# A change to a kernel

A Trainium2 kernel in Tile. Each change is traced through the code before it is run; then its result is given, and at the end why.

## The inputs

From the reference program:

~~~python
D_MODEL = 1024
BATCH = 1
SEQ = 1024
DEPTH = 1
CONV_WIDTH = D_MODEL
CONV_K = 3
HEAD_DIM = 64
N_Q_HEADS = 8
N_KV_HEADS = 2
GQA_GROUP = N_Q_HEADS // N_KV_HEADS
WINDOW = 128
BLOCK = WINDOW
ROPE_THETA = 10000.0
Q_WIDTH = N_Q_HEADS * HEAD_DIM
KV_WIDTH = N_KV_HEADS * HEAD_DIM
D_FF = 2816
FFN_CONV_K = 3
EPS = 1e-5
IN_SIZES = (CONV_WIDTH, CONV_WIDTH, CONV_WIDTH, Q_WIDTH, KV_WIDTH, KV_WIDTH, D_MODEL, D_MODEL)
IN_WIDTH = sum(IN_SIZES)
IN_SPLITS = tuple(int(c) for c in np.cumsum(IN_SIZES)[:-1])
kernel_name = "hybrid_shortconv_swa_sinks_convffn"
_drawn_inputs = setup_inputs
def setup_inputs(seed: int = 0) -> dict:
    key = jax.random.key(seed)
    ks = jax.random.split(key, 20)
    f32 = jnp.float32
    def nrm(k, shape, scale):
        return jax.random.normal(k, shape, f32) * scale
    x = jax.random.normal(ks[0], (BATCH, SEQ, D_MODEL), f32)
    positions = jnp.broadcast_to(jnp.arange(SEQ, dtype=jnp.int32), (BATCH, SEQ))
    return {
        "x": x,
        "positions": positions,
        "norm_mix_w": 1.0 + nrm(ks[1], (DEPTH, D_MODEL), 0.02),
        "w_in": nrm(ks[2], (DEPTH, D_MODEL, IN_WIDTH), D_MODEL ** -0.5),
        "b_in": nrm(ks[3], (DEPTH, IN_WIDTH), 0.02),
        "conv_mix_w": nrm(ks[4], (DEPTH, CONV_K, CONV_WIDTH), CONV_K ** -0.5),
        "w_conv_out": nrm(ks[5], (DEPTH, CONV_WIDTH, D_MODEL), CONV_WIDTH ** -0.5),
        "w_attn_out": nrm(ks[6], (DEPTH, Q_WIDTH, D_MODEL), Q_WIDTH ** -0.5),
        "b_attn_out": nrm(ks[7], (DEPTH, D_MODEL), 0.02),
        "sinks": nrm(ks[8], (DEPTH, N_Q_HEADS), 1.0),
        "w_mix_out": nrm(ks[9], (DEPTH, D_MODEL, D_MODEL), D_MODEL ** -0.5),
        "norm_ffn_w": 1.0 + nrm(ks[10], (DEPTH, D_MODEL), 0.02),
        "w_ffn_up": nrm(ks[11], (DEPTH, D_MODEL, 2 * D_FF), D_MODEL ** -0.5),
        "ffn_conv_w": nrm(ks[12], (DEPTH, FFN_CONV_K, D_FF), FFN_CONV_K ** -0.5),
        "ffn_conv_b": nrm(ks[13], (DEPTH, D_FF), 0.02),
        "w_ffn_down": nrm(ks[14], (DEPTH, D_FF, D_MODEL), D_FF ** -0.5),
        "norm_final_w": 1.0 + nrm(ks[15], (D_MODEL,), 0.02),
    }
def setup_inputs(seed=0):
    import zlib
    import numpy as np
    out = dict(_drawn_inputs(seed))
    spreads = {}
    factors = {'norm_mix_w': 2.783,
     'b_attn_out': 44.096,
     'sinks': 64.0,
     'norm_ffn_w': 12.652,
     'ffn_conv_b': 17.574,
     'norm_final_w': 8.172,
     'b_in': 3.464}
    for name, (base, spread) in spreads.items():
        noise = np.random.default_rng([zlib.crc32(name.encode()), seed]).standard_normal(out[name].shape)
        drawn = base * np.exp(spread * noise) if base else spread * noise
        out[name] = __import__('jax').numpy.asarray(drawn.astype(out[name].dtype))
    for name, factor in factors.items():
        out[name] = (out[name] * factor).astype(out[name].dtype)
    return out
~~~

## The kernel

This version passes the check below. Parts that the changes do not touch are left out, as marked.

~~~python
from contextlib import ExitStack
import numpy as np
import concourse.bass as bass
import concourse.tile as tile
from concourse import mybir
from concourse._compat import with_exitstack
F32 = mybir.dt.float32
F32R = mybir.dt.float32r
I32 = mybir.dt.int32
AF = mybir.ActivationFunctionType
ALU = mybir.AluOpType
P = 128
D = 1024
T = 1024
KC = D // P
NT = T // P
DFF = 2816
NF = DFF // P
NG = NF // 2
HD = 64
WIN = 128
EPS = 1e-5
N_ACT = 16
N_TMP = 2
N_WARM = (16, 2, 5)
SCALE = HD ** -0.5
MAGIC = 12582912.0
TWO_PI = 6.283185307179586
NEG = -3.0e38
COL_BIN = 0
COL_CW = COL_BIN + 46
COL_BAO = COL_CW + 24
COL_FW = COL_BAO + 8
COL_FB = COL_FW + 3 * NF
COL_SINK = COL_FB + NF
N_COL = COL_SINK + 8
CST_ID = 0
CST_FREQ = 128
CST_MASK = CST_FREQ + 32
N_CST = CST_MASK + 512
U_Q, U_K, U_V = 0, 4, 5
U_C, U_X, U_B = 6, 14, 22
U_GC, U_GA = 30, 38
def pieces_of_inv_two_pi(n):
    from fractions import Fraction
    rest = 1 / (2 * Fraction(314159265358979323846264338327950288419716939937510, 10 ** 50))
    out = []
    for _ in range(n):
        e = 0
        while rest * Fraction(2) ** e < 2 ** 11:
            e += 1
        k = int(rest * Fraction(2) ** e)
        out.append(float(Fraction(k) / Fraction(2) ** e))
        rest -= Fraction(k) / Fraction(2) ** e
    return out
@with_exitstack
def hybrid_kernel(ctx, tc, x, pos, cst, pcol, norms, w_in, w_ao, w_co, w_mix, w_up, w_down, out):
    nc = tc.nc
    const = ctx.enter_context(tc.tile_pool(name="const", bufs=1))
    small = ctx.enter_context(tc.tile_pool(name="small", bufs=3))
    actp = ctx.enter_context(tc.tile_pool(name="actp", bufs=N_ACT))
    tmpp = ctx.enter_context(tc.tile_pool(name="tmpp", bufs=N_TMP))
    rawp = ctx.enter_context(tc.tile_pool(name="rawp", bufs=2))
    dram = ctx.enter_context(tc.tile_pool(name="dram", bufs=1, space=bass.MemoryType.DRAM))
    psum = tc.alloc_tile_pool(name="psum", bufs=4, space=bass.MemoryType.PSUM)
    midp = tc.alloc_tile_pool(name="midp", bufs=2)
    wp = tc.alloc_tile_pool(name="wp", bufs=3)
    big = tc.alloc_tile_pool(name="big", bufs=1, side="right")
    def act(name, dt=F32, shape=(P, T)):
        return actp.tile(list(shape), dt, name=name, tag="act")
    def tmp(name, dt=F32, shape=(P, T)):
        return tmpp.tile(list(shape), dt, name=name, tag="tmp")
    def mid(name, dt=F32, shape=(P, 4, T)):
        return midp.tile(list(shape), dt, name=name, tag="mid")
    def ps(name, shape=(P, T)):
        return psum.tile(list(shape), F32, name=name, tag="mm")
    cst_sb = const.tile([P, N_CST], F32, name="cst_sb")
    pcol_sb = const.tile([P, N_COL], F32, name="pcol_sb")
    ident = cst_sb[:, CST_ID:CST_ID + P]
    masks = [cst_sb[:, CST_MASK + 256 * i:CST_MASK + 256 * (i + 1)] for i in range(2)]
    eps = const.tile([P, 1], F32, name="eps")
    def pc(i):
        return pcol_sb[:, i:i + 1]
    def norm_weights(i):
        wb = act(f"nw{i}")
        tc.keep_in_program_order(nc.scalar.dma_start(wb, norms[i:i + 1, :].broadcast_to([P, D])))
        return wb
    def load_unit(src, name):
        raw = rawp.tile([P, 1024], F32, name=f"raw_{name}", tag="raw")
        nc.sync.dma_start(raw, src)
        return raw
    def split_unit(raw, name, spare=False, eng=None):
        if spare:
            hi, lo = act(f"wh_{name}", F32R), act(f"wl_{name}", F32R)
        else:
            hl = wp.tile([P, 2, 1024], F32R, name=f"w_{name}", tag="w")
            hi, lo = hl[:, 0], hl[:, 1]
        split(raw, hi, lo, eng)
        return hi, lo
    def unit(src, name, spare=False):
        return split_unit(load_unit(src, name), name, spare)
    def split(src, hi, lo, eng=None):
        first = nc.scalar.copy(hi, src)
        (eng or nc.vector).tensor_sub(lo, src, hi.bitcast(F32))
        return first
    def mm3(dst, ah, al, bh, bl, first, last):
        nc.tensor.matmul(dst, ah, bh, start=first, stop=False)
        nc.tensor.matmul(dst, ah, bl, start=False, stop=False)
        nc.tensor.matmul(dst, al, bh, start=False, stop=last)
    def rstd_of(sums, name):
        st = small.tile([P, 6], F32, name=f"st_{name}", tag="st")
        if len(sums) > 1:
            nc.vector.tensor_add(st[:, 0:1], sums[0], sums[1])
            sums = [st[:, 0:1]]
        nc.scalar.activation(st[:, 2:3], sums[0], AF.Sqrt, bias=eps, scale=1.0 / D)
        nc.vector.tensor_scalar(st[:, 1:2], sums[0], 1.0 / D, EPS, op0=ALU.mult, op1=ALU.add)
        nc.vector.reciprocal(st[:, 3:4], st[:, 2:3])
        nc.vector.scalar_tensor_tensor(st[:, 4:5], st[:, 3:4], st[:, 1:2], st[:, 3:4], op0=ALU.mult, op1=ALU.mult)
        nc.vector.tensor_scalar(st[:, 4:5], st[:, 4:5], -0.5, 1.5, op0=ALU.mult, op1=ALU.add)
        nc.vector.tensor_mul(st[:, 5:6], st[:, 3:4], st[:, 4:5])
        return st[:, 5:6]
    def square_sum(xt, junk, name):
        ss = small.tile([P, 1], F32, name=f"ss_{name}", tag="ss", bufs=4)
        nc.scalar.activation(junk, xt, AF.Square, accum_out=ss)
        return ss
    def norm_rows(xt, wb, name):
        y = act(f"y_{name}")
        r = rstd_of([square_sum(xt, y, name)], name)
        nc.vector.scalar_tensor_tensor(y, xt, r, wb, op0=ALU.mult, op1=ALU.mult)
        return y
    turned = {}
    def norm_cols(y, u, t, name, step=None):
        if step is not True:
            tp = turned[name] = ps(f"tp_{name}", (P, KC, P))
            for kc in range(KC):
                nc.tensor.transpose(tp[:, kc], y[:, kc * P:(kc + 1) * P], ident)
        if step is not False:
            cols = slice(t * P, (t + 1) * P)
            split(turned[name], u[:, 0, :, cols], u[:, 1, :, cols])
    def gemm_part(acc, w, u, cols, kcs=range(KC)):
        for kc in kcs:
            f = slice(kc * P, (kc + 1) * P)
            mm3(acc[:, cols], w[0][:, f], w[1][:, f], u[:, 0, kc, cols], u[:, 1, kc, cols], kc == 0, kc == KC - 1)
    halves = [slice(h * 512, (h + 1) * 512) for h in range(2)]
    def gemm_feat(w, u, name):
        acc = ps(f"ps_{name}")
        for cols in halves:
            gemm_part(acc, w, u, cols)
        return acc
    def rope_angles():
# ... lines 151 to 155 left out
        a1r, ri, a2 = a1.bitcast(F32R), ri.bitcast(I32), ang
        yield v.tensor_copy(posf, posi)
        yield v.tensor_mul(ang, posf.unsqueeze(2).broadcast_to([P, NT, 32]),
                           cst_sb[:, CST_FREQ:CST_FREQ + 32].unsqueeze(1).broadcast_to([P, NT, 32]))
        yield v.tensor_copy(a1r, ang)
        yield v.tensor_sub(ang, ang, a1)
        yield v.tensor_scalar_mul(f, a1, c[0])
        yield v.tensor_copy(ri, f)
        yield v.tensor_copy(rr, ri)
        yield v.tensor_sub(acc, f, rr)
        v = nc.gpsimd
        for a, ci in ((a2, c[0]), (a1, c[1]), (a2, c[1]), (a1, c[2])):
            yield v.tensor_scalar_mul(f, a, ci)
            yield v.tensor_scalar_add(rr, f, MAGIC)
            yield v.tensor_scalar_sub(rr, rr, MAGIC)
            yield v.tensor_sub(f, f, rr)
            yield v.tensor_add(acc, acc, f)
        v = nc.vector
        for a, ci in ((a2, c[2]), (a1, c[3]), (a2, c[3]), (a1, c[4])):
            yield v.scalar_tensor_tensor(acc, a, ci, acc, op0=ALU.mult, op1=ALU.add)
        yield v.tensor_scalar_add(f, acc, MAGIC)
        yield v.tensor_scalar_sub(f, f, MAGIC)
        yield v.tensor_sub(ang, acc, f)
        yield v.tensor_scalar_add(acc, acc, 0.25)
        yield v.tensor_scalar_add(f, acc, MAGIC)
        yield v.tensor_scalar_sub(f, f, MAGIC)
        yield v.tensor_sub(rr, acc, f)
        for i in range(2):
            for dst, src, sign in ((cost, rr, 1), (sint, ang, 2 * i - 1)):
                nc.scalar.activation(dst[:, :, :, i], src.unsqueeze(2).broadcast_to([P, NT, 2, 32]), AF.Sin, scale=sign * TWO_PI)
        tables.extend([cost, sint])
    def turn_on(n=99):
        for _ in zip(range(n), angles):
            pass
    def rope_table(src, name):
        tp = ps(f"tp_{name}", (P, NT, P))
        for t in range(NT):
            nc.tensor.transpose(tp[:, t], src[:, t].rearrange("p a b f -> p (a b f)"), ident)
        dst = act(name)
        nc.scalar.copy(dst, tp.rearrange("p t q -> p (t q)"))
        return dst
    posi = const.tile([P, NT], I32, name="posi")
    warm = const.tile([P, 1], F32, name="warm")
    posf = const.tile([P, NT], F32, name="posf")
    u = big.tile([P, 2, KC, T], F32R, name="u1", tag="u")
    tables = []
    angles = rope_angles()
    xts, ys, early, ps_early = {}, {}, {}, {}
    zero = const.tile([P, 512], mybir.dt.bfloat16, name="zero")
    def keep_warm(n):
        z = ps("warm_up", (P, 512))
        for _ in range(n):
            nc.tensor.matmul(z, zero[:, :P], zero, start=True, stop=True)
    def load_x(t):
        xts[t] = act(f"x_{t}")
        nc.sync.dma_start(xts[t], x[t * P:(t + 1) * P, :])
    def rows_of(t):
        ys[t] = norm_rows(xts[t], wb, f"a{t}")
    def cols_of(t, step=None):
        norm_cols(ys[t], u, t, f"a{t}", step)
    def part(name, qt):
        if qt == 0:
            ps_early[name] = ps(f"ps_{name}")
        cols = slice(qt * 256, (qt + 1) * 256)
        for a, b in ((0, 0), (1, 0), (0, 1)):
            for kc in range(KC):
                f = slice(kc * P, (kc + 1) * P)
                nc.tensor.matmul(ps_early[name][:, cols], early[name][a][:, f], u[:, b, kc, cols],
                                 start=(a + b + kc) == 0, stop=b == 1 and kc == KC - 1)
    with tc.manual_schedule(engines={mybir.EngineType.PE, mybir.EngineType.Activation, mybir.EngineType.DVE, mybir.EngineType.SP, mybir.EngineType.Pool}):
        nc.vector.memset(eps, EPS)
        nc.scalar.activation(warm, eps, AF.Sqrt)
        nc.gpsimd.memset(zero, 0.0)
        keep_warm(N_WARM[0])
        load_x(0)
        nc.scalar.dma_start(posi, pos)
        nc.scalar.dma_start(cst_sb[:, CST_FREQ:CST_MASK], cst[:, CST_FREQ:CST_MASK])
        wb = act("nw0")
        nc.sync.dma_start(wb, norms[0:1, :].broadcast_to([P, D]))
        load_x(1)
        nc.sync.dma_start(cst_sb[:, :CST_FREQ], cst[:, :CST_FREQ])
# ... lines 237 to 246 left out
        keep_warm(N_WARM[1])
        cols_of(0, True)
        early["k"] = split_unit(raw_k, "k", eng=nc.gpsimd)
        turn_on(5)
        cols_of(1)
        keep_warm(N_WARM[2])
        raw_q1 = load_unit(w_in[U_Q + 1], "q1")
        load_x(5)
        load_x(6)
# ... lines 256 to 263 left out
        cols_of(2)
        early["q1"] = split_unit(raw_q1, "q1")
        rows_of(4)
        part("q0", 0)
# ... lines 268 to 291 left out
    def rope_load(acc, col, name):
        r, sw = act(f"r_{name}"), act(f"sw_{name}")
        nc.scalar.activation(r, acc, AF.Identity, bias=pc(col))
        for b in range(4):
            o = b ^ 1
            nc.gpsimd.dma_start(sw[b * 32:(b + 1) * 32], r[o * 32:(o + 1) * 32])
        return r, sw, name
    def rope(part):
        r, sw, name = part
        q = tmp(f"q_{name}")
        nc.vector.tensor_mul(q, r, cos)
        nc.vector.tensor_mul(sw, sw, sin)
        nc.vector.tensor_add(q, q, sw)
        return q
# ... lines 306 to 310 left out
    def rope_keys(part):
        k = rope(part)
        for g in range(2):
            split(k[own[g]], ks[g][own[g]], kl[own[g]])
        for g in range(2):
            nc.vector.tensor_copy(ks[g][other[g]], ks[g][own[g]].bitcast(F32))
    def rope_queries(part, c):
        q = rope(part)
        for g in range(2):
            split(q[own[g]], qs[g][own[g], c], qs[g][other[g], c])
# ... lines 321 to 334 left out
    nc.scalar.activation(vraw, pv, AF.Identity, bias=pc(COL_BIN + U_V))
# ... lines 336 to 338 left out
    w_fill, ps_fill = {}, {}
    def fill_split(f, raw):
        w_fill[f] = split_unit(raw, f"fill{f}")
    def fill_part(f, h, kcs):
        if h == 0 and kcs[0] == 0:
            ps_fill[f] = ps(f"ps_fill{f}")
        gemm_part(ps_fill[f], w_fill[f], u, halves[h], kcs)
    def fill_evict(f):
        col, alloc = fillers[f]
        filled[f] = alloc(f"fill{f}")
        return nc.scalar.activation(filled[f], ps_fill[f], AF.Identity, bias=pc(COL_BIN + col))
    class Step:
        def __init__(self, i):
            self.n, self.g = steps[i]
            self.name = f"{self.n}{self.g}"
            self.queries = slice(self.n * P, (self.n + 1) * P)
        def scores(self):
            rows, g = own[self.g], self.g
            w0 = max(0, self.n - 1) * P
            kc = slice(w0, w0 + 256)
            self.s = ps(f"s{self.name}", (P, 4, 256))
            for c in range(4):
                nc.tensor.matmul(self.s[:, c], qs[g][:, c, self.queries], ks[g][:, kc], start=True, stop=False)
                nc.tensor.matmul(self.s[:, c], qs[g][rows, c, self.queries], kl[rows, kc], start=False, stop=True)
        def maxima(self):
            self.p = tmp(f"p{self.name}", F32, (P, 4, 256))
            self.st = st = small.tile([P, 5, 4], F32, name=f"sm{self.name}", tag="sm")
            for c in range(4):
                nc.vector.tensor_tensor_reduce(
                    out=self.p[:, c], in0=self.s[:, c], in1=masks[0 if self.n == 0 else 1], scale=SCALE,
                    scalar=pc(COL_SINK + 4 * self.g + c), op0=ALU.add, op1=ALU.max, accum_out=st[:, 0, c:c + 1])
            nc.vector.tensor_scalar_mul(st[:, 1], st[:, 0], -1.0)
            nc.vector.tensor_add(st[:, 3], st[:, 1], pcol_sb[:, COL_SINK + 4 * self.g:COL_SINK + 4 * self.g + 4])
        def exps(self):
            p, st = self.p, self.st
            for c in range(4):
                nc.scalar.activation(p[:, c], p[:, c], AF.Exp, bias=st[:, 1, c:c + 1], accum_out=st[:, 2, c:c + 1])
            nc.scalar.activation(st[:, 4], st[:, 3], AF.Exp)
        def norms(self):
            p, st = self.p, self.st
            nc.vector.tensor_add(st[:, 2], st[:, 2], st[:, 4])
            nc.vector.reciprocal(st[:, 3], st[:, 2])
            nc.vector.tensor_mul(p, p, st[:, 3].unsqueeze(2).broadcast_to([P, 4, 256]))
        def turn(self):
            self.pt = pt = ps(f"pt{self.name}", (P, 2, 4, P))
            for k2 in range(2):
                for c in range(4):
                    nc.tensor.transpose(pt[:, k2, c], self.p[:, c, k2 * P:(k2 + 1) * P], ident)
        def split(self):
            self.hl = [act(f"p{x}{self.name}", F32R, (P, 2, 4, P)) for x in "hl"]
            split(self.pt, *self.hl)
        def values(self):
            n0 = max(0, self.n - 1)
            self.o = ps(f"o{self.name}", (P, 4, P))
            for i in range(4):
                nc.tensor.matmul(self.o, vs[self.g][:, n0 + i // 2], self.hl[i % 2][:, i // 2], start=i == 0, stop=i == 3)
        def rest(self):
            self.os = act(f"os{self.name}", F32, (P, 4, P))
            r = other[self.g]
            return nc.scalar.copy(self.os[r], self.o[r])
        def total(self):
            r = own[self.g]
            nc.vector.tensor_add(self.os[r], self.o[r], self.os[other[self.g]])
        def store(self):
            r = own[self.g]
            return split(self.os[r], qs[0][r, :, self.queries], qs[1][r, :, self.queries])
# ... lines 405 to 416 left out
    with tc.manual_schedule(engines={mybir.EngineType.PE, mybir.EngineType.Activation, mybir.EngineType.DVE}):
# ... lines 418 to 426 left out
        for i, step in enumerate(st):
# ... lines 428 to 453 left out
            if f + 1 in raws and h == 1:
                fill_split(f + 1, raws[f + 1])
            if i == len(st) - 3:
                raw_ao = [load_unit(w_ao[q], f"ao{q}") for q in range(2)]
            if i == len(st) - 1:
                wa = [split_unit(raw_ao[0], "ao0")]
            step.values()
        st[-1].rest()
        st[-1].total()
        after_attention = st[-1].store().ins
        wa.append(split_unit(raw_ao[1], "ao1"))
    gas = filled[:8]
    def conv_c(i):
        c = tmp(f"c{i}")
        nc.scalar.activation(c, gemm_feat(unit(w_in[U_C + i], f"c{i}"), u, f"c{i}"), AF.Identity, bias=pc(COL_BIN + U_C + i))
        return c
    def conv_x(i, c, px=None):
        if px is None:
            px = gemm_feat(unit(w_in[U_X + i], f"x{i}"), u, f"x{i}")
        nc.vector.scalar_tensor_tensor(c, px, pc(COL_BIN + U_X + i), c, op0=ALU.add, op1=ALU.mult)
        t = tmp(f"cv{i}")
        nc.vector.tensor_scalar_mul(t, c, pc(COL_CW + 2 * 8 + i))
        nc.vector.scalar_tensor_tensor(t[:, 1:], c[:, :-1], pc(COL_CW + 8 + i), t[:, 1:], op0=ALU.mult, op1=ALU.add)
        nc.vector.scalar_tensor_tensor(t[:, 2:], c[:, :-2], pc(COL_CW + i), t[:, 2:], op0=ALU.mult, op1=ALU.add)
        return t
    def conv_b(i, t, z):
        pb = gemm_feat(unit(w_in[U_B + i], f"b{i}"), u, f"b{i}")
        nc.vector.scalar_tensor_tensor(t, pb, pc(COL_BIN + U_B + i), t, op0=ALU.add, op1=ALU.mult)
        split(t, z[:, i % 2, 0], z[:, i % 2, 1])
    t_0 = conv_x(0, filled[8], ps_fill[9])
    ms = gas
    for q in range(4):
        if q > 1:
            wa.append(unit(w_ao[q], f"ao{q}"))
        for jj in range(2):
            j = 2 * q + jj
# ... lines 490 to 492 left out
            for cols in halves:
                for c in range(4):
                    f = slice((jj * 4 + c) * P, (jj * 4 + c + 1) * P)
                    mm3(ya[:, cols], wa[q][0][:, f], wa[q][1][:, f], qs[0][:, c, cols], qs[1][:, c, cols], c == 0, c == 3)
            nc.vector.scalar_tensor_tensor(ms[j], ya, pc(COL_BAO + j), gas[j], op0=ALU.add, op1=ALU.mult)
    ycs = [None] * 8
    zs = [None] * 4
    def conv_out(gr, hc):
        wc = unit(w_co[gr, hc], f"co{gr}{hc}")
        z = zs[gr]
        for jj in range(4):
            j = 4 * hc + jj
            yp = ps(f"yp{gr}{j}")
            for cols in halves:
                for k2 in range(2):
                    f = slice(k2 * 512 + jj * P, k2 * 512 + (jj + 1) * P)
                    mm3(yp[:, cols], wc[0][:, f], wc[1][:, f], z[:, k2, 0, cols], z[:, k2, 1, cols], k2 == 0, k2 == 1)
            if gr == 0:
                ycs[j] = act(f"yc{j}")
                nc.vector.tensor_copy(ycs[j], yp)
            else:
                nc.vector.tensor_add(ycs[j], yp, ycs[j])
    for gr in range(4):
        z = zs[gr] = mid(f"z{gr}", F32R, (P, 2, 2, T))
        if gr == 0:
            t = t_0
        else:
            c = conv_c(2 * gr)
            conv_out(gr - 1, 0)
# ... lines 522 to 528 left out
    def gate_conv(j):
        gs = tmp(f"gc{j}")
        nc.scalar.activation(gs, gemm_feat(unit(w_in[U_GC + j], f"gc{j}"), u, f"gc{j}"), AF.Sigmoid, bias=pc(COL_BIN + U_GC + j))
        return gs
    def merge(j, gs):
        nc.vector.tensor_mul(gs, gs, ycs[j])
        nc.vector.tensor_add(gs, gs, ms[j])
        hi, lo = act(f"mh{j}", F32R), act(f"ml{j}", F32R)
        split(gs, hi, lo)
        merged.append((hi, lo))
    def token_tile(pairs, wts, t, name):
        yp = ps(f"{name}_{t}")
        tok = slice(t * P, (t + 1) * P)
        for hc in range(2):
            dst = yp[:, hc * 512:(hc + 1) * 512]
            for k, (hi, lo) in enumerate(pairs):
                wh, wl = wts[k // 2][hc]
                f = slice((k % 2) * 512, (k % 2 + 1) * 512)
                mm3(dst, hi[:, tok], lo[:, tok], wh[:, f], wl[:, f], k == 0, k == len(pairs) - 1)
        return yp
    def token_weights(w, gr, name, spare=False):
        return [unit(w[gr, hc], f"{name}{gr}{hc}", spare) for hc in range(2)]
    x1 = [None] * NT
    def add_first(t, yp):
        if t % 4 == 0:
            x1m = mid(f"x1_{t // 4}")
            for i in range(4):
                x1[t + i] = x1m[:, i]
        xr = tmp(f"xr{t}")
        tc.keep_in_program_order(nc.sync.dma_start(xr, x[t * P:(t + 1) * P, :]))
        nc.vector.tensor_add(x1[t], yp, xr)
    def add_next(t, yp):
        nc.vector.tensor_add(x1[t], yp, x1[t])
    def token_group(pairs, w, gr, name, add):
        wts = [token_weights(w, gr, name)]
        for t in range(NT):
            add(t, token_tile(pairs, wts, t, f"{name}p{gr}"))
# ... lines 566 to 575 left out
        merge(j, gate_conv(j))
    for j in range(6, 8):
        merge(j, gate_conv(j))
    tc.keep_in_program_order(nc.scalar.activation(warm, eps, AF.Sqrt))
    token_group(merged[2:4], w_mix, 1, "mx", add_next)
    wb = norm_weights(1)
    big.release()
    blka = tc.alloc_tile_pool(name="blka", bufs=8, side="right", reuse_waits="tile")
    xsp = dram.tile([NT, P, D], F32, name="xsp")
    hsp = dram.tile([NF, P, T], F32, name="hsp")
    def blk(pool, name, dt=F32R, shape=(P, 4, 512)):
        return pool.tile(list(shape), dt, name=name, tag="blk")
    uf = {}
    bs = {}
    banks1 = []
    def bank1(name, shape=(P, 512)):
        return banks1[0].tile(list(shape), F32, name=name, tag="mm")
    def rows2(t):
        ys[t] = norm_rows(x1[t], wb, f"b{t}")
        nc.gpsimd.dma_start(xsp[t], x1[t])
    def cols2(t):
        th, cols = t // 4, slice(t % 4 * P, (t % 4 + 1) * P)
        for kh in range(2):
            if (kh, th) not in uf:
                uf[kh, th] = blk(blka, f"uf{kh}{th}", F32)
            tp = ps(f"tp_b{t}{kh}", (P, 4, P)) if t < 6 else bank1(f"tp_b{t}{kh}", (P, 4, P))
            for kc in range(4):
                nc.tensor.transpose(tp[:, kc], ys[t][:, (kh * 4 + kc) * P:(kh * 4 + kc + 1) * P], ident)
            nc.scalar.copy(uf[kh, th][:, :, cols], tp)
    def parts_of(pool, key, name):
        if key not in bs:
            bs[key] = blk(pool, f"b{name}h"), blk(pool, f"b{name}l")
        return bs[key]
    def block_parts(pool, key, src, cols, name):
        hi, lo = parts_of(pool, key, name)
        split(src, hi[:, :, cols], lo[:, :, cols])
    whole = slice(0, 512)
    wts = [token_weights(w_mix, 2, "mx", True), token_weights(w_mix, 3, "mx")]
    raws_up, parts_up, sums_up = {}, {}, {}
    where = {1: 0, 2: 1, 4: 2}
    def load_up(p):
        pools = (rawp, "raw") if p == 0 else (actp, "act")
        raws_up[p] = [pools[0].tile([P, 2, 512], F32, name=f"ru{p}{i}", tag=pools[1]) for i in range(2)]
        for i in range(2):
            nc.sync.dma_start(raws_up[p][i], w_up[2 * p + 1 - i])
    def block_of(p, i):
        return raws_up[p][i // 2][:, (0, 1, 1, 0)[i]]
    def sum_up(p, j, eng):
        if p not in sums_up:
            sums_up[p] = [act(f"su{p}{i}", F32, (P, 2, 512)) for i in range(2)] if p == 0 else blk(blkb, f"su{p}", F32)
        st = sum_of(p)
        a, b = {1: (block_of(p, 3), block_of(p, 2)), 2: (st[0], block_of(p, 0)),
                3: (block_of(p, 0), block_of(p, 3)), 4: (st[1], block_of(p, 1))}[j]
        eng.tensor_add(st[j - 1], a, b)
    def sum_of(p):
        t = sums_up[p]
        return [t[i // 2][:, i % 2] if p == 0 else t[:, i] for i in range(4)]
    def prep_up(p, q, eng=None, step=None):
        eng = eng or nc.vector
        src = None
        if step != 1:
            for j in {6: (1, 2), 7: (3,), 3: (4,)}.get(q, ()):
                sum_up(p, j, eng)
            parts_up[p, q] = act(f"pu{p}{q}", F32R, (P, 2, 512))
        src = block_of(p, where[q]) if q in where else sum_of(p)[{5: 0, 6: 1, 7: 2, 3: 3}[q]]
        t = parts_up[p, q]
        if step != 1:
            nc.scalar.copy(t[:, 0], src)
        if step != 0:
            nc.vector.tensor_sub(t[:, 1], src, t[:, 0].bitcast(F32))
    banks, tabs = {}, {}
    factor = {1: "11", 2: "21", 3: "22", 4: "t4", 5: "t1", 6: "t2", 7: "t3"}
    bank_of = {1: "z", 2: "z", 6: "w", 7: "x", 4: "x", 5: "y", 3: "y"}
    def bank(p, q):
        key = p, bank_of[q]
        if key not in banks:
            banks[key] = bank1(f"p{key[1]}{p}")
        return banks[key]
    def product(p, q):
        dst, w, (bh, bl) = bank(p, q), parts_up[p, q], bs[factor[q]]
        more = q in (2, 4, 3)
        for kc in range(4):
            f = slice(kc * P, (kc + 1) * P)
            first, last = kc == 0 and not more, kc == 3
            for i, (a, b) in enumerate(((w[:, 0, f], bh), (w[:, 0, f], bl), (w[:, 1, f], bh))):
                nc.tensor.matmul(dst, a, b[:, kc], start=first and i == 0, stop=last and i == 2, skip_group_check=more)
    v = nc.vector
    def copy_first(p):
        tabs[p] = act(f"uv{p}", F32, (P, 2, 512)), rawp.tile([P, T], F32, name=f"ga{p}", tag="raw"), tmp(f"gt{p}")
        nc.scalar.copy(tabs[p][0][:, 0], banks[p, "z"])
    def take_v(p):
        uv = tabs[p][0]
        v.tensor_sub(uv[:, 0], banks[p, "w"], uv[:, 0])
    def take_u(p):
        uv = tabs[p][0]
        v.tensor_add(uv[:, 1], banks[p, "x"], uv[:, 0])
    def take_22(p):
        uv, a, _ = tabs[p]
        v.tensor_sub(a[:, 512:], uv[:, 1], banks[p, "y"])
    def take_21(p):
        uv, a, t = tabs[p]
        v.tensor_add(a[:, :512], banks[p, "x"], uv[:, 0])
        nc.scalar.activation(t, a, AF.Identity, bias=pc(COL_FB + p), scale=pc(COL_FW + 2 * NF + p))
    def taps(p):
        _, a, t = tabs[p]
        v.scalar_tensor_tensor(t[:, 1:], a[:, :-1], pc(COL_FW + NF + p), t[:, 1:], op0=ALU.mult, op1=ALU.add)
        v.scalar_tensor_tensor(t[:, 2:], a[:, :-2], pc(COL_FW + p), t[:, 2:], op0=ALU.mult, op1=ALU.add)
    def silu(p):
        t = tabs[p][2]
        nc.scalar.activation(t, t, AF.Silu)
    def take_12(p):
        uv = tabs[p][0]
        v.tensor_sub(uv[:, 0], banks[p, "y"], uv[:, 0])
    def gated(p):
        uv, _, t = tabs[p]
        v.tensor_mul(t[:, :512], banks[p, "z"], t[:, :512])
        v.tensor_mul(t[:, 512:], uv[:, 0], t[:, 512:])
        nc.gpsimd.dma_start(hsp[p], t)
    steps_of = {1: [(1, copy_first)], 6: [(1, take_v)], 7: [(1, take_u)], 5: [(1, take_22)], 2: [],
                4: [(1, take_21), (2, taps), (3, silu)], 3: [(1, take_12), (3, gated)]}
    for t in range(NT):
        add_next(t, token_tile(merged[4:8], wts, t, "mxp2"))
        rows2(t)
        if t > 1:
            cols2(t - 2)
        if t == 4:
            load_up(0)
        if t == 6:
            for kh, key in ((0, "11"), (1, "21")):
                block_parts(blka, key, uf[kh, 0], whole, key)
            prep_up(0, 1)
            prep_up(0, 2)
    wp.release()
    midp.release()
    psum.release()
    banks1.append(tc.alloc_tile_pool(name="psum1", bufs=8, space=bass.MemoryType.PSUM, reuse_waits="tile"))
    blkb = tc.alloc_tile_pool(name="blkb", bufs=7, reuse_waits="tile")
    tn = {}
    def token_sums(h, eng):
        c = slice(h * 256, (h + 1) * 256)
        b11, b12, b21, b22 = [uf[k][:, :, c] for k in ((0, 0), (0, 1), (1, 0), (1, 1))]
        tn[1, h] = tmp(f"tn1{h}", F32, (P, 4, 256))
        tn[3, h] = act(f"tn3{h}", F32, (P, 4, 256))
        eng.tensor_sub(tn[1, h], b11, b12)
        yield block_parts(blkb, "t1", tn[1, h], c, "t1")
        eng.tensor_add(tn[1, h], tn[1, h], b22)
        yield block_parts(blkb, "t2", tn[1, h], c, "t2")
        eng.tensor_sub(tn[3, h], b12, b22)
        yield block_parts(blkb, "t3", tn[3, h], c, "t3")
        yield eng.tensor_sub(tn[1, h], b21, tn[1, h])
    g0, g1 = token_sums(0, nc.gpsimd), token_sums(1, nc.vector)
    product(0, 1)
    copy_first(0)
    load_up(1)
    cols2(6)
    product(0, 2)
    next(g0)
    cols2(7)
    prep_up(1, 1)
    prep_up(1, 2)
    product(1, 1)
    copy_first(1)
    next(g1)
    next(g0)
    next(g1)
    prep_up(0, 6, nc.gpsimd)
    product(1, 2)
    load_up(2)
    prep_up(1, 6, nc.gpsimd)
    next(g0)
    next(g1)
    prep_up(0, 7)
    prep_up(1, 7)
    prep_up(0, 5)
    prep_up(1, 5)
    block_parts(blka, "22", uf[1, 1], whole, "22")
    next(g0)
    next(g1)
    for h in range(2):
        block_parts(blka, "t4", tn[1, h], slice(h * 256, (h + 1) * 256), "t4")
    KEEP, EARLY = 5, 3
    begun, weights_down = {}, {}
    def down_parts(c, half, early=False):
        if c not in weights_down:
            raw = act(f"rd{half}{c}")
            nc.sync.dma_start(raw.rearrange("p (h n) -> p h n", h=2), w_down[c // 2].rearrange("h p (b n) -> p b h n", b=2)[:, c % 2])
            if early:
                w = [act(f"wd{half}{c}{i}", F32R) for i in range(2)]
            else:
                t = blk(blka, f"wd{half}{c}", F32R, (P, 2, T))
                w = [t[:, 0], t[:, 1]]
            split(raw, *w)
        else:
            w = weights_down[c]
        hr = rawp.tile([P, 512], F32, name=f"hr{half}{c}", tag="raw")
        nc.sync.dma_start(hr, hsp[c, :, half * 512:(half + 1) * 512])
        h = act(f"hp{half}{c}", F32R, (P, 2, 512))
        split(hr, h[:, 0], h[:, 1])
        return h, w
    LEAD = 6
    order = [(p, q) for q in (6, 7, 5, 4, 3) for p in range(2)]
    order += [(p, q) for p in range(2, NF) for q in (1, 6, 7, 5, 2, 4, 3)]
    made = set(parts_up)
    with tc.manual_schedule(engines={mybir.EngineType.PE, mybir.EngineType.Activation, mybir.EngineType.DVE, mybir.EngineType.SP}):
        for n in range(len(order) + 3):
            if n < len(order):
                product(*order[n])
            for lag in (1, 2, 3):
                if 0 <= n - lag < len(order):
                    p1, q1 = order[n - lag]
                    for l, step in steps_of[q1]:
                        if l == lag:
                            step(p1)
            for step in (1, 0):
                m = n + LEAD - step
                if m < len(order) and order[m] not in made:
                    if order[m][1] == 7 and step == 0 and order[m][0] + 1 < NF and order[m][0] + 1 not in raws_up:
                        load_up(order[m][0] + 1)
                    prep_up(*order[m], step=step)
            m = n + LEAD - len(order)
            if m >= 0 and m % 2 == 0 and m < 2 * EARLY:
                begun[m // 2] = down_parts(m // 2, 0, True)
    wb = norm_weights(2)
    squares = act("squares")
    def down_products(yp, i, c, hc, part):
        h, w = part
        tok = slice(i * P, (i + 1) * P)
        cols = slice(hc * 512, (hc + 1) * 512)
        mm3(yp[hc], h[:, 0, tok], h[:, 1, tok], w[0][:, cols], w[1][:, cols], c == turns[0], c == turns[-1])
    def finish(t, yp, pieces, products):
        rows = slice(t * P, (t + 1) * P)
        xt, y = tmp(f"xt{t}"), act(f"y_f{t}")
        nc.sync.dma_start(xt, xsp[t])
        sums = []
        for i, cols in enumerate(pieces):
            products(cols)
            for hc in range(cols.start // 512, cols.stop // 512):
                nc.vector.tensor_add(xt[:, halves[hc]], yp[hc], xt[:, halves[hc]])
            sums.append(square_sum(xt[:, cols], squares[:, cols], f"f{t}{i}"))
            nc.vector.tensor_mul(y[:, cols], xt[:, cols], wb[:, cols])
        r = rstd_of(sums, f"f{t}")
        if t == NT - 1:
            nc.scalar.mul(y[:, halves[0]], y[:, halves[0]], r)
            nc.sync.dma_start(out[rows, halves[0]], y[:, halves[0]])
            nc.vector.tensor_scalar_mul(y[:, halves[1]], y[:, halves[1]], r)
            nc.scalar.dma_start(out[rows, halves[1]], y[:, halves[1]])
        else:
            nc.scalar.mul(y, y, r)
            nc.sync.dma_start(out[rows, :], y)
    for half in range(2):
        yps = [[bank1(f"dnp{half}{i}{hc}") for hc in range(2)] for i in range(4)]
        turns = list(range(NF)) if half == 0 else list(range(NF - KEEP, NF)) + list(range(NF - KEEP))
        for c in turns[:-KEEP]:
            part = begun.pop(c) if c in begun else down_parts(c, half)
            weights_down.pop(c, None)
            for i in range(4):
                for hc in range(2):
# ... lines 833 to 838 left out
        for i in range(4):
            last = half == 1 and i == 3
            def products(cols):
                for hc in range(cols.start // 512, cols.stop // 512):
                    for c, part in kept:
                        down_products(yps[i], i, c, hc, part)
            finish(half * 4 + i, yps[i], halves if last else [slice(0, D)], products)
    blkb.release()
    blka.release()
    banks1[0].release()
def _units_of_columns(w, starts):
    cols = np.concatenate([np.asarray(s) for s in starts])
    v = w[:, cols].reshape(KC, P, len(starts), P)
    return np.ascontiguousarray(v.transpose(2, 1, 0, 3)).reshape(len(starts), P, KC * P)
def _units_of_row_pairs(w):
    n = w.shape[0] // (2 * P)
    v = w.reshape(n, 2, P, 2, 512)
    return np.ascontiguousarray(v.transpose(0, 3, 2, 1, 4)).reshape(n, 2, P, 1024)
def _layout(x, positions, norm_mix_w, w_in, b_in, conv_mix_w, w_conv_out, w_attn_out, b_attn_out, sinks,
# ... lines 858 to 867 left out
    ups = []
    for i in range(NF):
        ups += [i * P + a(P), DFF + i * P + a(P)]
    cols = [
        b_in[0][np.stack(starts, 1)],
        conv_mix_w[0].reshape(3 * 8, P).T,
        b_attn_out[0].reshape(8, P).T,
        ffn_conv_w[0].reshape(3 * NF, P).T,
        ffn_conv_b[0].reshape(NF, P).T,
        np.broadcast_to(sinks[0][None, :], (P, 8)),
    ]
    cst = np.zeros((P, N_CST), np.float32)
    cst[:, CST_ID:CST_ID + P] = np.eye(P, dtype=np.float32)
    q, k = a(P)[:, None], a(256)[None, :]
    cst[:, CST_MASK:CST_MASK + 256] = np.where(k <= q, 0.0, NEG)
    rel = q + P - k
    cst[:, CST_MASK + 256:CST_MASK + 512] = np.where((rel >= 0) & (rel < WIN), 0.0, NEG)
    expo = -(2.0 * a(32)) / HD
    cst[:, CST_FREQ:CST_FREQ + 32] = np.power(10000.0, expo).astype(np.float32)
# ... lines 887 to 899 left out
def kernel(**inputs):
# ... lines 901 to 905 left out
    for name, v in laid.items():
        v = np.ascontiguousarray(v)
        arrays[f"in_{name}"] = v
        args.append(nc.dram_tensor(f"in_{name}", v.shape, mybir.dt.from_np(v.dtype), kind="ExternalInput").ap())
    args.append(nc.dram_tensor("out_0", (T, D), F32, kind="ExternalOutput").ap())
    with tile.TileContext(nc, schedule_with_timeline_sim=True) as tc:
        hybrid_kernel(tc, *args)
    r = _run(nc, [arrays], core_ids=[0])
    return np.asarray(r.results[0]["out_0"]).reshape(1, T, D)
~~~

## The check

Each version is built for the chip and then run in the instruction-level simulator with its race detector on. The run must end, and the outputs must be finite and agree with the reference within bounds. A version can fail by a data race, a semaphore race, a deadlock, NaN or inf, wrong values, a read of memory that it has not written, or a refusal by the build. The simulator fills memory that was never written with NaN and refuses most reads of bytes that still belong to an earlier tile. Tile gives a tile its slot at its first write; tiles of one tag take their slots in the order in which the code first writes them, while other ready work may be reordered; a deadlock over slots is found when the kernel is built.

## Change 1, to the kernel above

~~~diff
--- before.py
+++ after.py
@@ -65,6 +65,8 @@
     psum = tc.alloc_tile_pool(name="psum", bufs=4, space=bass.MemoryType.PSUM)
     midp = tc.alloc_tile_pool(name="midp", bufs=2)
     wp = tc.alloc_tile_pool(name="wp", bufs=3)
+    edge = ctx.enter_context(tc.tile_pool(name="edge", bufs=1, side="right"))
+    edge.tile([P, 744], F32, name="edge")
     big = tc.alloc_tile_pool(name="big", bufs=1, side="right")
     def act(name, dt=F32, shape=(P, T)):
         return actp.tile(list(shape), dt, name=name, tag="act")
@@ -123,8 +125,8 @@
         ss = small.tile([P, 1], F32, name=f"ss_{name}", tag="ss", bufs=4)
         nc.scalar.activation(junk, xt, AF.Square, accum_out=ss)
         return ss
-    def norm_rows(xt, wb, name):
-        y = act(f"y_{name}")
+    def norm_rows(xt, wb, name, alloc=act):
+        y = alloc(f"y_{name}")
         r = rstd_of([square_sum(xt, y, name)], name)
         nc.vector.scalar_tensor_tensor(y, xt, r, wb, op0=ALU.mult, op1=ALU.mult)
         return y
@@ -591,7 +593,7 @@
     def bank1(name, shape=(P, 512)):
         return banks1[0].tile(list(shape), F32, name=name, tag="mm")
     def rows2(t):
-        ys[t] = norm_rows(x1[t], wb, f"b{t}")
+        ys[t] = norm_rows(x1[t], wb, f"b{t}", tmp)
         nc.gpsimd.dma_start(xsp[t], x1[t])
     def cols2(t):
         th, cols = t // 4, slice(t % 4 * P, (t % 4 + 1) * P)
@@ -613,6 +615,7 @@
     wts = [token_weights(w_mix, 2, "mx", True), token_weights(w_mix, 3, "mx")]
     raws_up, parts_up, sums_up = {}, {}, {}
     where = {1: 0, 2: 1, 4: 2}
+    PLAIN = 2
     def load_up(p):
         pools = (rawp, "raw") if p == 0 else (actp, "act")
         raws_up[p] = [pools[0].tile([P, 2, 512], F32, name=f"ru{p}{i}", tag=pools[1]) for i in range(2)]
@@ -622,22 +625,22 @@
         return raws_up[p][i // 2][:, (0, 1, 1, 0)[i]]
     def sum_up(p, j, eng):
         if p not in sums_up:
-            sums_up[p] = [act(f"su{p}{i}", F32, (P, 2, 512)) for i in range(2)] if p == 0 else blk(blkb, f"su{p}", F32)
+            sums_up[p] = [act(f"su{p}{i}", F32, (P, 2, 512)) for i in range(2)] if p == PLAIN else blk(blka, f"su{p}", F32)
         st = sum_of(p)
         a, b = {1: (block_of(p, 3), block_of(p, 2)), 2: (st[0], block_of(p, 0)),
                 3: (block_of(p, 0), block_of(p, 3)), 4: (st[1], block_of(p, 1))}[j]
         eng.tensor_add(st[j - 1], a, b)
     def sum_of(p):
         t = sums_up[p]
-        return [t[i // 2][:, i % 2] if p == 0 else t[:, i] for i in range(4)]
+        return [t[i // 2][:, i % 2] if p == PLAIN else t[:, i] for i in range(4)]
     def prep_up(p, q, eng=None, step=None):
         eng = eng or nc.vector
         src = None
         if step != 1:
-            for j in {6: (1, 2), 7: (3,), 3: (4,)}.get(q, ()):
+            for j in {6: (1, 2), 7: (3,), 3: (4,)}.get(q, ()) if p >= PLAIN else ():
                 sum_up(p, j, eng)
             parts_up[p, q] = act(f"pu{p}{q}", F32R, (P, 2, 512))
-        src = block_of(p, where[q]) if q in where else sum_of(p)[{5: 0, 6: 1, 7: 2, 3: 3}[q]]
+        src = block_of(p, q) if p < PLAIN else block_of(p, where[q]) if q in where else sum_of(p)[{5: 0, 6: 1, 7: 2, 3: 3}[q]]
         t = parts_up[p, q]
         if step != 1:
             nc.scalar.copy(t[:, 0], src)
@@ -647,18 +650,21 @@
     factor = {1: "11", 2: "21", 3: "22", 4: "t4", 5: "t1", 6: "t2", 7: "t3"}
     bank_of = {1: "z", 2: "z", 6: "w", 7: "x", 4: "x", 5: "y", 3: "y"}
     def bank(p, q):
-        key = p, bank_of[q]
+        key = p, q[0] if p < PLAIN else bank_of[q]
         if key not in banks:
             banks[key] = bank1(f"p{key[1]}{p}")
         return banks[key]
     def product(p, q):
-        dst, w, (bh, bl) = bank(p, q), parts_up[p, q], bs[factor[q]]
-        more = q in (2, 4, 3)
+        if p < PLAIN:
+            w, (bh, bl), more, done = parts_up[p, q[1]], bs[q[2]], q[1] in (1, 2), q[1] in (1, 2)
+        else:
+            w, (bh, bl), more, done = parts_up[p, q], bs[factor[q]], q in (2, 4, 3), True
+        dst = bank(p, q)
         for kc in range(4):
             f = slice(kc * P, (kc + 1) * P)
-            first, last = kc == 0 and not more, kc == 3
+            first, last = kc == 0 and not more, kc == 3 and done
             for i, (a, b) in enumerate(((w[:, 0, f], bh), (w[:, 0, f], bl), (w[:, 1, f], bh))):
-                nc.tensor.matmul(dst, a, b[:, kc], start=first and i == 0, stop=last and i == 2, skip_group_check=more)
+                nc.tensor.matmul(dst, a, b[:, kc], start=first and i == 0, stop=last and i == 2, skip_group_check=p >= PLAIN and more)
     v = nc.vector
     def copy_first(p):
         tabs[p] = act(f"uv{p}", F32, (P, 2, 512)), rawp.tile([P, T], F32, name=f"ga{p}", tag="raw"), tmp(f"gt{p}")
@@ -691,8 +697,22 @@
         v.tensor_mul(t[:, :512], banks[p, "z"], t[:, :512])
         v.tensor_mul(t[:, 512:], uv[:, 0], t[:, 512:])
         nc.gpsimd.dma_start(hsp[p], t)
+    def plain_first(p):
+        tabs[p] = None, rawp.tile([P, T], F32, name=f"ga{p}", tag="raw"), tmp(f"gt{p}")
+        nc.scalar.copy(tabs[p][1][:, :512], banks[p, "x"])
+    def plain_rest(p):
+        _, a, t = tabs[p]
+        nc.scalar.copy(a[:, 512:], banks[p, "y"])
+        nc.scalar.activation(t, a, AF.Identity, bias=pc(COL_FB + p), scale=pc(COL_FW + 2 * NF + p))
+    def plain_gated(p):
+        t = tabs[p][2]
+        v.tensor_mul(t[:, :512], banks[p, "z"], t[:, :512])
+        v.tensor_mul(t[:, 512:], banks[p, "w"], t[:, 512:])
+        nc.gpsimd.dma_start(hsp[p], t)
     steps_of = {1: [(1, copy_first)], 6: [(1, take_v)], 7: [(1, take_u)], 5: [(1, take_22)], 2: [],
-                4: [(1, take_21), (2, taps), (3, silu)], 3: [(1, take_12), (3, gated)]}
+                4: [(1, take_21), (2, taps), (3, silu)], 3: [(1, take_12), (3, gated)],
+                ("x", 2, "21"): [(1, plain_first)], ("y", 2, "22"): [(1, plain_rest), (2, taps), (3, silu)],
+                ("w", 1, "22"): [(3, plain_gated)]}
     for t in range(NT):
         add_next(t, token_tile(merged[4:8], wts, t, "mxp2"))
         rows2(t)
@@ -703,56 +723,41 @@
         if t == 6:
             for kh, key in ((0, "11"), (1, "21")):
                 block_parts(blka, key, uf[kh, 0], whole, key)
-            prep_up(0, 1)
+            prep_up(0, 3)
             prep_up(0, 2)
     wp.release()
     midp.release()
     psum.release()
     banks1.append(tc.alloc_tile_pool(name="psum1", bufs=8, space=bass.MemoryType.PSUM, reuse_waits="tile"))
     blkb = tc.alloc_tile_pool(name="blkb", bufs=7, reuse_waits="tile")
-    tn = {}
-    def token_sums(h, eng):
-        c = slice(h * 256, (h + 1) * 256)
-        b11, b12, b21, b22 = [uf[k][:, :, c] for k in ((0, 0), (0, 1), (1, 0), (1, 1))]
-        tn[1, h] = tmp(f"tn1{h}", F32, (P, 4, 256))
-        tn[3, h] = act(f"tn3{h}", F32, (P, 4, 256))
-        eng.tensor_sub(tn[1, h], b11, b12)
-        yield block_parts(blkb, "t1", tn[1, h], c, "t1")
-        eng.tensor_add(tn[1, h], tn[1, h], b22)
-        yield block_parts(blkb, "t2", tn[1, h], c, "t2")
-        eng.tensor_sub(tn[3, h], b12, b22)
-        yield block_parts(blkb, "t3", tn[3, h], c, "t3")
-        yield eng.tensor_sub(tn[1, h], b21, tn[1, h])
-    g0, g1 = token_sums(0, nc.gpsimd), token_sums(1, nc.vector)
-    product(0, 1)
-    copy_first(0)
+    def token_sums():
+        b11, b12, b21, b22 = [uf[k] for k in ((0, 0), (0, 1), (1, 0), (1, 1))]
+        def first(pool, key, src):
+            bs[key] = [blk(pool, f"b{key}h")]
+            nc.scalar.copy(bs[key][0], src)
+        def second(pool, key, src):
+            bs[key].append(blk(pool, f"b{key}l"))
+            v.tensor_sub(bs[key][1], src, bs[key][0].bitcast(F32))
+        v.tensor_sub(b11, b11, b12)
+        yield first(blkb, "t1", b11)
+        v.tensor_sub(b12, b12, b22)
+        yield first(blkb, "t3", b12)
+        yield second(blkb, "t1", b11)
+        v.tensor_add(b22, b22, b11)
+        yield
+        yield second(blka, "t3", b12)
+        yield first(blka, "t2", b22)
+        yield v.tensor_sub(b21, b21, b22)
+        yield second(blkb, "t2", b22)
+        yield first(blka, "t4", b21)
+        yield second(blkb, "t4", b21)
+    sums = token_sums()
     load_up(1)
-    cols2(6)
-    product(0, 2)
-    next(g0)
-    cols2(7)
-    prep_up(1, 1)
-    prep_up(1, 2)
-    product(1, 1)
-    copy_first(1)
-    next(g1)
-    next(g0)
-    next(g1)
-    prep_up(0, 6, nc.gpsimd)
-    product(1, 2)
-    load_up(2)
-    prep_up(1, 6, nc.gpsimd)
-    next(g0)
-    next(g1)
-    prep_up(0, 7)
-    prep_up(1, 7)
-    prep_up(0, 5)
-    prep_up(1, 5)
-    block_parts(blka, "22", uf[1, 1], whole, "22")
-    next(g0)
-    next(g1)
-    for h in range(2):
-        block_parts(blka, "t4", tn[1, h], slice(h * 256, (h + 1) * 256), "t4")
+    beside = {0: lambda: (prep_up(0, 0), prep_up(0, 1), cols2(6)), 1: lambda: (prep_up(1, 3), prep_up(1, 2)),
+              2: lambda: (prep_up(1, 0), prep_up(1, 1)), 3: lambda: (cols2(7), block_parts(blkb, "12", uf[0, 1], whole, "12")),
+              4: lambda: (block_parts(blkb, "22", uf[1, 1], whole, "22"), load_up(2))}
+    for n in range(10):
+        beside[5 + n] = lambda: next(sums)
     KEEP, EARLY = 5, 3
     begun, weights_down = {}, {}
     def down_parts(c, half, early=False):
@@ -773,9 +778,9 @@
         split(hr, h[:, 0], h[:, 1])
         return h, w
     LEAD = 6
-    order = [(p, q) for q in (6, 7, 5, 4, 3) for p in range(2)]
-    order += [(p, q) for p in range(2, NF) for q in (1, 6, 7, 5, 2, 4, 3)]
-    made = set(parts_up)
+    order = [(p, q) for p in range(PLAIN) for q in (("x", 3, "11"), ("x", 2, "21"), ("z", 0, "11"), ("z", 1, "21"))]
+    order += [(p, q) for i in range(2) for p in range(PLAIN) for q in ((("y", 3, "12"), ("w", 0, "12")), (("y", 2, "22"), ("w", 1, "22")))[i]]
+    order += [(p, q) for p in range(PLAIN, NF) for q in (1, 6, 7, 5, 2, 4, 3)]
     with tc.manual_schedule(engines={mybir.EngineType.PE, mybir.EngineType.Activation, mybir.EngineType.DVE, mybir.EngineType.SP}):
         for n in range(len(order) + 3):
             if n < len(order):
@@ -783,12 +788,14 @@
             for lag in (1, 2, 3):
                 if 0 <= n - lag < len(order):
                     p1, q1 = order[n - lag]
-                    for l, step in steps_of[q1]:
+                    for l, step in steps_of.get(q1, ()):
                         if l == lag:
                             step(p1)
+            if n in beside:
+                beside[n]()
             for step in (1, 0):
                 m = n + LEAD - step
-                if m < len(order) and order[m] not in made:
+                if m < len(order) and order[m][0] >= PLAIN:
                     if order[m][1] == 7 and step == 0 and order[m][0] + 1 < NF and order[m][0] + 1 not in raws_up:
                         load_up(order[m][0] + 1)
                     prep_up(*order[m], step=step)
~~~

### Trace

1. Hunks in order.
 - Pools: a right-side pool `edge` with one [P, 744] F32 tile, below `big`.
 - `norm_rows`: new argument `alloc=act`; `rows2` passes `tmp` (2 slots).
 - `sum_up`/`sum_of`: act tiles only for p == 2, otherwise `blka`.
 - `prep_up`, `bank`, `product`: a plain path for p < 2, with keys (bank, block, factor).
 - New `plain_first`, `plain_rest`, `plain_gated`; new `steps_of` keys.
 - t == 6 prepares blocks 3 and 2.
 - `token_sums` rewritten in place on `uf`, ten `next` calls; the pre-loop sequence moves into `beside`.
 - `order`, `steps_of.get`, and the guard replacing `made`.

2. Space, in bytes per partition, at the widest point. actp 65536, tmpp 8192, rawp 8192, midp 32768, wp 24576, big 65536: 204800. Visible const: cst 2688, pcol 174*4 = 696 padded to 704, eps/warm/posi/posf 32 each, zero 1024: 4544. small: st 96, ss 128, sm 288: 512. Total 209856, plus edge 2976 (a multiple of 32) is 212832. The Trainium skill's SBUF page gives about 208 KiB usable, leaving almost nothing. A const tile in left-out lines could matter; those lines cannot be added. Later, blkb (56 KiB) fits where wp and midp (24+32) were, and blka (64) where big was. Nothing printed exceeds the limit, but the margin is thin. The edge tile is never read, so it cannot yield NaN.

3. Does `tmp` with two slots stall `rows2`? At iteration t, y_b{t} needs the slot of y_b{t-2}, whose last readers are the transposes of `cols2(t - 2)`, written later in the same iteration. This loop is outside `manual_schedule`, so ready transposes may go first. They need y_b{t-2} and an mm slot, and their copies a `uf` slot. The mm slots ahead of them are freed by `add_next`, which needs no y. At t = 2, 6 and 7 the chain is y_b0, y_b4, y_b5, each with its cols2 in that iteration. No cycle. y_b6 and y_b7 remain until n = 0 and n = 3; the next tmp write is gt0 at n = 13.

4. Do the plain blocks give the same quantities? From the old formulas, `take_v` is w minus P1 and `take_22` is U minus P5, with all sums being additions. They are consistent with A11, A12 = the negated blocks 0,1 and A21, A22 = blocks 3,2: st1 = A21+A22−A11, uv0 = M6+M1, a[512:] = C22, z = −C11, and `take_12` gives −C12. Plain: x = b3·B11 + b2·B21 = C21, y = b3·B12 + b2·B22 = C22, z = −C11, w = b0·B12 + b1·B22 = −C12. C21 and C22 go to a[:512] and a[512:], −C11 and −C12 to the same columns as before. Signs agree even though `_layout` is partly left out.

5. Are all operands made before use? `order` has 16 plain entries: n 0–3 p0 x,x,z,z; 4–7 p1; 8–11 y0,w0,y1,w1 with "12"; 12–15 the same with "22". Blocks (0,3),(0,2) come at t == 6; (0,0),(0,1) at n = 0 for n = 2,3; (1,3),(1,2) at n = 1 for 4,5; (1,0),(1,1) at n = 2 for 6,7. "12" is made at n = 3, after `cols2(7)` fills the last columns; "22" at n = 4. All precede their products in program order.

6. Token sums. Next 1 (n=5): b11 −= b12, t1h. Next 2: b12 −= b22, t3h. Next 3: t1l. Next 4: b22 += b11, that is T2. Next 5: t3l. Next 6: t2h. Next 7: b21 −= b22. Next 8: t2l. Next 9: t4h. Next 10 (n=14): t4l. These equal the old t1..t4. Does the in-place write destroy a needed original? "11","21" were split at t == 6, "12","22" at n = 3,4, and b12 − b22 comes before b22 changes. Closed. Ten yields match ten calls. The first consumers, p = 2, begin at n = 16.

7. Slots in blka (8): four uf, 11h/l, 21h/l fill it. t3l at n=9 needs uf00, whose last reader is the add at n=8. t2h at n=10 takes uf01, last read by t3l. t4h at n=13 takes uf11, last read by t2l at n=12. uf10 frees after n=14. Persistent: 11, 21, t3l, t2h, t4h = 7, leaving one for su3 (n=18). su4 comes at n=25; su3's last reader is the step-1 subtraction for (3,3) at n=24. Closed.

8. Slots in blkb (7): 12h/l, 22h/l, t1h, t3h, t1l. t2l at n=12 waits for a slot of 12h/l, last read by the product at n=11, which depends on nothing later. t4l takes the other. The final seven are 22h/l, t1h/l, t3h, t2l, t4l. Exact fit without a cycle.

9. PSUM, 8 one-bank slots. First writes: x0, two for cols2(6), z0 (n=2), two for cols2(7) (n=3), x1, z1, y0, w0, y1, w1. x0 is read at n=2, x1 at n=6, and the transposes' tiles by their copies. At n=11 six stay: z, y, w of both. y0 frees at 13, y1 at 15, and z0/w0 at 16. p = 2 takes z at 16, w at 17, x at 18, y at 20. No bank is over-claimed by an engine that waits on a later instruction.

10. Accumulation flags: (x,3) has more False, so `start` is set at kc = 0; done False, so no stop. (x,2) has more True, no start, and stop at the end. z is 0 then 1, w 0 then 1, y 3 then 2: each bank starts once. The PSUM page says one `first_mm` clears its whole bank; each group owns its bank, so groups left open between products do not clear each other.

11. Plain steps: y0 at n=12, so rest 13, taps 14, silu 15; w0 at 13, gated at 16. For p1: 15, 16, 17, 18. `a` is complete before taps. `plain_gated` has one PSUM input and one SBUF input, legal by the PSUM page. ga0 and ga1 take rawp slots left by ru0, whose readers end at n=0; ga2 at n=17 follows taps(0) at n=14. tabs[p][0] is None but no plain step reads it.

12. act slots (16). At t = 6: merged 8, mx2 spare 4, nw1, pu03, pu02: 15. In the loop, at n=4: eight pu plus ru2, 10. At n=12: four plain pu, ru2 2, su2 2, three pu2, ru3 2: 13. At n=15 about 13, then uv2 joins as others free. Never over 16.

13. Names: `sums` in the lambdas is the outer generator, while `finish` has its own local. `factor`, `bs` lists of two and `steps_of.get` all resolve. `made`, `tn`, `g0` have no printed reader left. F32R halves are written by `scalar.copy` and `tensor_sub` into F32R tiles.

14. No fault was found. The riskiest new access is t2l taking a slot of 12h/l at n=12, closed by the product ("w", 0, "12") of p = 1 at n=11. The remaining doubt is the thin margin in step 2. The forecast is a pass.

Verdict before the run: it passes the check (chance of passing: 83 in 100).

### Result

The version passed the check.

## Why change 1 passed

A near version deadlocked:

~~~text
DeadlockException: Deadlock detected!
Tile su3_5868 (needed by I-5869, InstTensorTensor from kernel.py::632) is waiting for a slot of tag 'blk' of pool 'blkb' (bufs=7); all of that tag's slots are held by b22h_5606, b22l_5607, bt1h_5627, bt1l_5660, bt2l_5741, bt3h_5646, bt4l_5784.
If the tiles on a line above must be live at the same time, raise bufs= for their tag or give some of them another tag.
  line 918, in kernel: with tile.TileContext(nc, schedule_with_timeline_sim=True) as tc:
~~~

From that version to this one:

~~~diff
--- before.py
+++ after.py
@@ -626,5 +626,5 @@
     def sum_up(p, j, eng):
         if p not in sums_up:
-            sums_up[p] = [act(f"su{p}{i}", F32, (P, 2, 512)) for i in range(2)] if p == PLAIN else blk(blkb, f"su{p}", F32)
+            sums_up[p] = [act(f"su{p}{i}", F32, (P, 2, 512)) for i in range(2)] if p == PLAIN else blk(blka, f"su{p}", F32)
         st = sum_of(p)
         a, b = {1: (block_of(p, 3), block_of(p, 2)), 2: (st[0], block_of(p, 0)),
~~~

Fifteen `blk` slots exist, 8 in `blka` and 7 in `blkb`. From p = 2 on, `factor` names seven blocks ("11", "21", "22", "t1" to "t4"), each a high and a low tile: 14 tiles held until the last product, leaving one slot for `sums_up`.

Both pools reach this state without a cycle. In `blkb`, `t2l` and `t4l` reuse the slots of `b12h` and `b12l`, last read by `("w", 0, "12")` of p = 1 at n = 11. That leaves 22h, 22l, t1h, t1l, t3h, t2l and t4l: all seven. In `blka`, t3l, t2h and t4h join 11h, 11l, 21h and 21l. The eighth slot is `uf[1, 0]`, last read by t4l at n = 14. So `blk(blka, f"su{p}", F32)` finds a slot at n = 18 for su3, and su3's last read at n = 24 precedes su4 at n = 25.

The near version asked `blkb` instead. Its message lists exactly those seven tiles as holders while `su3` waits. All are needed by later p, so none is released. The deciding rule, a slot per live tile of a tag, is in the message and the code.

In the kernel before the change, "22" and "t4" were in `blka` and `blkb` held only t1, t2 and t3: six tiles, so su fitted there.

On a chip. No chip run of this version is shown, and a pass in the simulator leaves that open.

The trace in hindsight. The forecast was right. Steps 7 and 8 decided it: they counted seven lasting tiles in each pool's final state plus one free `blka` slot for su3, and the seven of step 8 are the very holders that the near version's message prints.

Step 9 is false in "y at 20": in `(1, 6, 7, 5, 2, 4, 3)` from n = 16, q = 5 comes at n = 19. The bank count still holds, since `plain_gated(1)` at n = 18 is the last reader of any bank of p < 2.

Step 11 dates ga2 by its `tile()` call in `copy_first` at n = 17. Its first write, which takes the slot, is `take_22` at n = 20, so the reuse after taps(0) is still safe.

Step 2's thin margin was left as a doubt; the pass settles that the build found space. Step 4's signs leaned on the old formulas with `_layout` partly unseen; the pass supports that the plain path agrees with those formulas. Step 12's "Never over 16" was counted only up to about n = 15; the pass settles the build.

To carry over. When a change moves long-lived tiles between pools that share a tag scheme, list which tiles remain live in each pool after the set-up and check that every later recurring tile is drawn from the pool with a slot left.
